# A change to a kernel

A Trainium2 kernel in raw Bass. Each change is traced through the code before it is run; then its result is given, and at the end why.

## The inputs

From the reference program:

~~~python
D_MODEL = 1024
BATCH = 1
SEQ = 1024
DEPTH = 1
DEC_BATCH = 8
DEC_SEQ = 8
PAST_LEN = 256
PAGE_SIZE = 128
ATT_WIDTH = D_MODEL // 2
SSM_WIDTH = D_MODEL - ATT_WIDTH
HEAD_DIM = 64
V_DIM = 2 * HEAD_DIM
N_HEADS = ATT_WIDTH // V_DIM
SSM_GROUP = 16
N_SSM_GROUPS = SSM_WIDTH // SSM_GROUP
SSM_STATE = 64
N_EXPERTS = 16
N_EXPERT_GROUPS = 4
EXPERTS_PER_GROUP = N_EXPERTS // N_EXPERT_GROUPS
TOP_K = 2
D_EXPERT = 512
Q_BLOCK = 128
DN_ALPHA = (2 * DEPTH) ** 0.25
DN_BETA = (8 * DEPTH) ** -0.25
LN_EPS = 1e-5
RMS_EPS = 1e-5
kernel_name = "hymba_s5_diffattn_moe_deepnorm_step"
~~~

The reference program's inputs, by name, type and shape:

~~~text
x_prompt: float32 [1, 1024, 1024]
x_sample: float32 [8, 8, 1024]
cache_k: float32 [1, 20, 128, 4, 128]
cache_v: float32 [1, 20, 128, 4, 128]
state_ssm_re: float32 [1, 8, 32, 64]
state_ssm_im: float32 [1, 8, 32, 64]
page_table: int32 [8, 2]
w_in: float32 [1, 1024, 2048]
w_out: float32 [1, 1024, 1024]
ln1_g: float32 [1, 1024]
ln1_b: float32 [1, 1024]
ln2_g: float32 [1, 1024]
ln2_b: float32 [1, 1024]
lambda_q1: float32 [1, 64]
lambda_k1: float32 [1, 64]
lambda_q2: float32 [1, 64]
lambda_k2: float32 [1, 64]
subln_g: float32 [1, 128]
ssm_lambda_re: float32 [1, 32, 64]
ssm_lambda_im: float32 [1, 32, 64]
ssm_log_dt: float32 [1, 32]
ssm_b_re: float32 [1, 32, 64, 16]
ssm_b_im: float32 [1, 32, 64, 16]
ssm_c_re: float32 [1, 32, 16, 64]
ssm_c_im: float32 [1, 32, 16, 64]
ssm_d: float32 [1, 512]
ssm_w_glu: float32 [1, 512, 512]
ssm_b_glu: float32 [1, 512]
router_w: float32 [1024, 16]
router_bias: float32 [16]
moe_w_gate: float32 [1, 16, 1024, 512]
moe_w_up: float32 [1, 16, 1024, 512]
moe_w_down: float32 [1, 16, 512, 1024]
~~~

## The kernel

This version passes the check below. Parts that the changes do not touch are left out, as marked.

~~~python
from contextlib import ExitStack
import numpy as np
import concourse.bass as bass
from concourse import mybir
F32 = mybir.dt.float32
I32 = mybir.dt.int32
F32R = mybir.dt.float32r
ALU = mybir.AluOpType
ACT = mybir.ActivationFunctionType
AX = mybir.AxisListType
P = 128
D = 1024
KD = D // P
SEQ = 1024
NB_DEC, T_DEC = 8, 8
NS = NB_DEC * T_DEC
N = SEQ + NS
QB = SEQ // P
NBLK = QB + 1
H = 4
DH = 64
W = 512
# ... lines 23 to 26 left out
L = 8
CH = SEQ // L
NC = CH + 1 + NB_DEC
G, GC, ST = 32, 16, 64
PR = G // 2
# ... lines 32 to 34 left out
NEG = -1.0e30
# ... lines 36 to 38 left out
SLOTB = 128
# ... lines 40 to 46 left out
def semaphores(nc, stage):
# ... lines 48 to 50 left out
    def sem(name):
        taken.append(nc.alloc_semaphore(name))
        return taken[-1]
# ... lines 54 to 56 left out
        self.eng, self.sem, self.n = eng, sem, 0
# ... lines 58 to 61 left out
def attend(nc, io, s):
    steps = [(h, i) for h in range(H) for i in range(QB)]
    with ExitStack() as c:
        sb = lambda n, sh, dt=F32: c.enter_context(nc.sbuf_tensor(n, sh, dt))
        sem = semaphores(nc, c)
        bias = sb("bias", [P, H, SEQ])
# ... lines 68 to 82 left out
        q_kept = [sem(f"q_kept{h}") for h in range(H)]
# ... lines 84 to 90 stand in the diff
        with nc.Block() as block:
            @block.sync
            def _(sp):
                for h in range(H):
                    sp.dma_start(qn[h][:, :], s.qd[:, h, :]).then_inc(q_in[h], 16)
                    sp.dma_start(bias[:, h, :], io["c_bias"][:, h, :]).then_inc(bias_in[h], 16)
                    if h == 0:
                        sp.dma_start(s.v[:, 0:QB, :], io["new_v_prompt"][0, 0].rearrange("(b p) h d -> p b (h d)", p=P)) \
                            .then_inc(v_in, 16)
                        sp.dma_start(s.v[0:NS, QB, :], io["new_v_sample"][0].rearrange("b t h d -> (b t) (h d)")) \
                            .then_inc(v_in, 16)
# ... lines 102 to 108 stand in the diff
                if i == 0:
# ... lines 110 to 239 left out
        src = io[cache][0].rearrange("n p h d -> n p (h d)")[bass.ds(page, 1), :, :]
# ... lines 241 to 244 left out
        sb = lambda n, sh, dt=F32: c.enter_context(nc.sbuf_tensor(n, sh, dt))
        sem = semaphores(nc, c)
# ... lines 247 to 250 left out
        two = sb("two", [P, NS])
# ... lines 252 to 361 left out
                    nc.vector.tensor_scalar(st[:, h, 1:2], st[:, h, 0:1], -1.0, None, ALU.mult).then_inc(m["negated"], 1)
# ... lines 363 to 433 left out
    lo = b0 * P + at
# ... lines 435 to 437 left out
    hi = NB_DEC * P - need
# ... lines 439 to 441 left out
        sb = lambda n, sh, dt=F32: c.enter_context(nc.sbuf_tensor(n, sh, dt))
        sem = semaphores(nc, c)
# ... lines 444 to 447 left out
        g_in, seq, rooted, scaled, turned, kept = (sem(n) for n in "hn_g hn_seq hn_root hn_scaled hn_turned hn_kept".split())
# ... lines 449 to 499 left out
QP = 4
NQ = PR // QP
# ... lines 502 to 509 stand in the diff
    return (cut(0, n), cut(n, 2 * n), cut(2 * n, 3 * n), cut(3 * n, 4 * n), cut(4 * n, 6 * n), cut(6 * n, 8 * n),
            qp[:, 8 * n:10 * n])
def project_scan(nc, io, s):
    spans = [(0, 384), (384, 384), (768, 320)]
    tiles = ([("u", t) for t in range(L)] + [("us", 0)] + [("v", t) for t in range(L)] + [("vs", 0)]
             + [("q", h, n) for h in range(H) for n in range(3)]
             + [("k", h, n) for h in range(H) for n in range(3)] + [("kn", b) for b in range(NBLK)])
    group_of = [{"u": 0, "us": 0, "v": 1, "vs": 1, "q": 2, "k": 3, "kn": 4}[t[0]] for t in tiles]
# ... lines 518 to 525 stand in the diff
        return spans[tiles[i][2]][1] if tiles[i][0] in ("q", "k") else W
# ... lines 527 to 530 left out
    with ExitStack() as c:
        sb = lambda n, sh, dt=F32: c.enter_context(nc.sbuf_tensor(n, sh, dt))
        sem = semaphores(nc, c)
        xT = [sb(f"xT{i}", [P, KD, N], F32R) for i in range(2)]
        wi = [sb(f"wi{i}", [P, KD, W], F32R) for i in range(2)]
        raw = sb("w_raw", [P, RING, W])
# ... lines 537 to 560 stand in the diff
        u1, u2, u3, u4 = (sb(f"u{n}", [P, QP, GC]) for n in range(4))
        g1, g2, g3, g4 = (sb(f"g{n}", [P, QP, GC]) for n in range(4))
        h0 = sb("h0", [P, 2, PR, NB_DEC])
        hn = sb("hn", [P, 2, PR, NB_DEC])
        fin = sb("fin", [P, 2, PR])
        par = sb("par", [P, 3, PR])
        cs = sb("cs", [P, 2, 2, PR])
        mg = sb("mg", [P, 2, PR])
# ... lines 569 to 575 stand in the diff
        x_in = [sem(f"x_in{i}") for i in range(2)]
        w_in = [sem(f"w_in{i}") for i in range(RING)]
        (xt_made, xt_high, xt_kept, w_free, w_high, w_split, tile_made, a_kept, id_in, lm_in, lm_sum, lm_exp, lam_seq) = (
# ... lines 579 to 596 stand in the diff
            eng.dma_start(raw[:, n % RING, :], wv[:, k, w_at[g]:w_at[g] + W]).then_inc(w_in[n % RING], 16)
        with nc.Block() as block:
            @block.sync
            def _(sp):
                def load_x(b):
                    if b >= 2:
                        sp.wait_ge(xt_made, b - 1)
                    src = io["x_prompt"][0].rearrange("(n t) d -> t n d", t=L)[b] if b < QB else \
# ... lines 605 to 609 left out
                def load_quarter(k):
                    if k >= 1:
                        sp.wait_ge(k_kept, k)
                        sp.wait_ge(ca_ready, k)
                    sp.dma_start(qp[:, :], io["l_qp"][:, k, :]).then_inc(qp_in, 16)
                def load_us8(k):
                    if k == 0:
# ... lines 617 to 622 stand in the diff
                    z = staged.index(i)
                    kind, r = tiles[i], tile_rows(i)
                    sp.wait_ge(a_kept, i + 1)
                    src = stg[0:r, z % 4, 0:tile_cols(i)]
# ... lines 627 to 630 left out
                    if kind[0] == "v":
                        dst = io["new_v_prompt"][0, 0].rearrange("(n t) h d -> t n (h d)", t=L)[kind[1]]
# ... lines 633 to 657 left out
                for i, kind in enumerate(tiles):
# ... lines 659 to 662 left out
                    if kind[0] not in "uk":
# ... lines 664 to 687 stand in the diff
            @block.tensor
            def _(pe):
# ... lines 690 to 730 left out
                flat = lambda t, q: t[:, q, :, :].rearrange("p b c -> p (b c)")
# ... lines 732 to 749 stand in the diff
                        if g % 4 == 3:
                            last.then_inc(u_made, 1)
                def turn_powers(k, half):
                    out = X[1 - half]
                    for j in range(2):
                        q = 2 * half + j
                        pe.transpose(out[:, 256 * j:256 * j + P], flat(pr, q), s.ident[:, :])
                        last = pe.transpose(out[:, 256 * j + P:256 * j + 2 * P], flat(pi, q), s.ident[:, :])
                    last.then_inc(vt_made, 1)
                def chunk_ends(k):
# ... lines 760 to 776 left out
                    for q in range(QP):
                        if q >= 2:
                            pe.wait_ge(t_kept, 2 * k + q - 1)
                        for r in range(2):
                            half = slice(ST * r, ST * r + ST)
                            pe.matmul(X[q][half, 0:NC], VT[:, q, 0, half], U[:, 2 * q + r, :], start=True, stop=True)
# ... lines 783 to 842 stand in the diff
                def powers_of_c(k):
                    q = slice(QP * k, QP * k + QP)
# ... lines 845 to 854 left out
                    pool.sem_inc(ca_ready, 1)
                def rotations(k):
                    q = slice(QP * k, QP * k + QP)
# ... lines 858 to 864 stand in the diff
                    ch(nc.gpsimd.tensor_copy(Ei[:, :, 1:2], cs[:, 1, 1, q].unsqueeze(2)))
# ... lines 866 to 875 left out
                for k in range(NQ):
                    if k >= 1:
                        rotations(k)
                    pool.wait_ge(qp_in, 16 * (k + 1))
                    ch(nc.gpsimd.tensor_scalar(cbi, cbi, -1.0, None, ALU.mult))
                    pool.sem_inc(negated, 1)
                    ch(nc.gpsimd.tensor_scalar(cim, cim, -1.0, None, ALU.mult))
# ... lines 883 to 889 stand in the diff
            @block.vector
            def _(dve):
                ch = Chain(dve, seq)
                ts, tt, stt = nc.vector.tensor_scalar, nc.vector.tensor_tensor, nc.vector.scalar_tensor_tensor
                def low_x(b):
                    dve.wait_ge(xt_high, b + 1)
                    r = rows(b)
                    for half in range(2):
                        src = bank[4 + 2 * (b % 2) + half][:, :].rearrange("p (k t) -> p k t", k=4)[:, :, 0:r]
# ... lines 899 to 954 left out
                def cmul(re_out, im_out, re, im, xr, xi):
                    tt(u1[:, :, :], re, wide(xr, GC), ALU.mult)
                    tt(u2[:, :, :], im, wide(xi, GC), ALU.mult)
                    tt(u3[:, :, :], im, wide(xr, GC), ALU.mult)
# ... lines 959 to 973 stand in the diff
                    dve.wait_ge(e_ready, k + 1)
                    dve.wait_ge(v_kept, QP * k + QP)
# ... lines 976 to 986 left out
                def states(k):
# ... lines 988 to 990 left out
                    ch(tt(V[:, 0, :, 1:CH + 1], w1, gr, ALU.subtract))
# ... lines 992 to 998 stand in the diff
                        dve.wait_ge(h_in, 32)
                    r8, i8 = wide(a8[:, 0, q], NB_DEC), wide(a8[:, 1, q], NB_DEC)
# ... lines 1001 to 1004 left out
                    ch(tt(hw[3], h0[:, 0, q, :], i8, ALU.mult))
                    tt(hw[0], hw[0], hw[1], ALU.subtract)
# ... lines 1007 to 1026 stand in the diff
                    if i + 1 < NBLK:
                        low_x(i + 1)
                    if i == 1:
                        angles_of_a()
# ... lines 1031 to 1039 stand in the diff
                    if i in at_A:
                        k = at_A.index(i)
                        dve.wait_ge(k_made, k + 1)
                        tt(kcol[:, :], X[0][:, 0:GQ * GC], kd, ALU.add).then_inc(k_kept, 1)
                    if i in at_B:
# ... lines 1045 to 1054 stand in the diff
                def high_x(b):
                    act.wait_ge(xt_made, b + 1)
                    r = rows(b)
                    for half in range(2):
                        src = bank[4 + 2 * (b % 2) + half][:, :].rearrange("p (k t) -> p k t", k=4)[:, :, 0:r]
# ... lines 1060 to 1089 left out
                def keep_powers(k, half):
                    act.wait_ge(vt_made, 2 * k + half + 1)
# ... lines 1092 to 1097 stand in the diff
                            .then_inc(u_kept, 1)
                def keep_chunk_ends(k):
                    keep_powers(k, 1)
                    act.wait_ge(us_made, k + 1)
                    copy(U[:, :, CH + 1:], X[1][:, 0:GQ * NB_DEC].rearrange("p (g n) -> p g n", g=GQ)).then_inc(us_kept, 1)
                    for half in range(2):
# ... lines 1104 to 1148 stand in the diff
                high_w(0)
                for i in range(len(tiles)):
# ... lines 1151 to 1155 left out
                    if i == 2:
                        act.wait_ge(angles, 1)
                        nc.scalar.activation(mg[:, 0, :], ld[:, :], ACT.Exp).then_inc(exps, 1)
                        nc.scalar.activation(mg[:, 1, :], ld[:, :], ACT.Exp, scale=float(L)).then_inc(exps, 1)
                        act.wait_ge(absd, 1)
                        act.wait_ge(zeroed, 1)
# ... lines 1162 to 1184 stand in the diff
    ch(nc.vector.bn_stats(st[0:n, 1, :], r[:, 512:D]))
# ... lines 1186 to 1189 left out
    ch(nc.vector.tensor_scalar(r, r, mv[0:n, 0:1], mv[0:n, 3:4], ALU.subtract, ALU.mult))
# ... lines 1191 to 1197 stand in the diff
        sem = semaphores(nc, c)
        wg = sb("wg", [P, W // P, W])
# ... lines 1200 to 1206 stand in the diff
        xT = [wg[:, 2 * k:2 * k + 2, :].rearrange("p a (k t) -> p (a k) t", t=P) for k in range(2)]
        lg, lb, xn0, xn1 = (s.raw[:, DOWN_AT + k * D:DOWN_AT + (k + 1) * D] for k in range(4))
        xn = [xn0, xn1]
        st, mv = sb("mst", [P, 2, 6]), sb("mmv", [P, 4])
        bk = [c.enter_context(nc.psum_tensor(f"pm{k}", [P, 512], F32)) for k in range(8)]
        wo_in = [sem(f"mi_wo{k}") for k in range(2)]
        w_high, w_split, a_high, a_split = (sem("mi_" + n) for n in "w_high w_split a_high a_split".split())
# ... lines 1214 to 1219 left out
        with nc.Block() as block:
# ... lines 1221 to 1248 left out
            def _(pe):
                pe.wait_ge(wg_in, 16)
                for i, (k, n) in enumerate(glu):
                    if i >= 4:
# ... lines 1253 to 1259 stand in the diff
                pe.wait_ge(tanhed, len(glu))
                pe.wait_ge(w_split, KD)
# ... lines 1262 to 1298 left out
            def _(pool):
                pool.wait_ge(b_in, 16)
                nc.gpsimd.tensor_scalar(bh[:, :], bh[:, :], 0.5, None, ALU.mult).then_inc(b_halved, 1)
            @block.vector
            def _(dve):
# ... lines 1304 to 1310 stand in the diff
                        nc.vector.tensor_tensor(wo[1][:, i, :], rr[i % 2][:, :], wo[0][:, i, :].bitcast(F32),
                                                ALU.subtract).then_inc(w_split, 1)
                def low_a(b):
# ... lines 1314 to 1323 stand in the diff
                ch = Chain(dve, seq)
                nc.vector.memset(s.lgt[:, QB, :], 0.0).then_inc(lgt_zeroed, 1)
# ... lines 1326 to 1347 left out
            def _(act):
                act.wait_ge(b_halved, 1)
                for i, (k, n) in enumerate(glu):
                    a, m = spans[n]
# ... lines 1352 to 1358 stand in the diff
                        nc.scalar.activation(wo[0][:, i, :], rr[i % 2][:, :], ACT.Copy).then_inc(w_high, 1)
                def high_a(b):
                    r = rows(b)
                    if b >= 2:
# ... lines 1363 to 1371 stand in the diff
                for b in range(NBLK):
# ... lines 1373 to 1390 left out
        sb = lambda n, sh, dt=F32: c.enter_context(nc.sbuf_tensor(n, sh, dt))
        sem = semaphores(nc, c)
        rb = sb("rb", [P, E])
        before = sb("before", [P, P])
# ... lines 1395 to 1398 left out
        same = sb("same", [P, 2 * NBLK, P])
        holds = sb("holds", [P, 2 * NBLK, NSB + 1])
        place, blk = sb("place", [P, 2, NBLK]), sb("blk", [P, 2, NBLK])
# ... lines 1402 to 1406 left out
        sc, sel, M, gate, rank, eq, slot, lo = (big("r_" + n) for n in "sc sel M gate rank eq slot lo".split())
        grp = lambda n: sb(n, [P, NBLK, EG])
        h1, h2, l1, l2, m1, m2, gs, ig, fg = (grp("r_" + n) for n in "h1 h2 l1 l2 m1 m2 gs ig fg".split())
        one = lambda n: sb(n, [P, NBLK])
# ... lines 1411 to 1416 left out
        (c_in, seq, tanhed, ones_set, m_ready, counted, slots_ready, placed) = (
            sem("ro_" + n) for n in "c_in seq tanhed ones m_ready counted slots placed".split())
# ... lines 1419 to 1571 left out
        sb = lambda n, sh, dt=F32: c.enter_context(nc.sbuf_tensor(n, sh, dt))
        sem = semaphores(nc, c)
# ... lines 1574 to 1823 left out
        sb = lambda n, sh, dt=F32: c.enter_context(nc.sbuf_tensor(n, sh, dt))
        sem = semaphores(nc, c)
# ... lines 1826 to 1832 left out
        bk = [c.enter_context(nc.psum_tensor(f"pc{k}", [P, D], F32)) for k in range(3)]
        st, mv = sb("cst", [P, 2, 6]), sb("cmv", [P, NBLK, 5])
        l_in, seq, diag_set, taken, var_ready, rooted, stats_ready, normalised, weighted, biased = (
            sem("co_" + n) for n in "l_in seq diag taken var rooted stats normalised weighted biased".split())
# ... lines 1837 to 1936 left out
    ident = np.eye(P, dtype=np.float32)
    slope = 2.0 ** (-8.0 * np.arange(1, H + 1, dtype=np.float32) / H)
    dist = np.arange(P)[:, None] - (np.arange(SEQ)[None, :] - (SEQ - P))
    bias = np.where(dist[:, None, :] >= 0, -slope[None, :, None] * dist[:, None, :], NEG)
    r = np.arange(P)
    seq, t = (r % NS) // T_DEC, r % T_DEC
    past = PAST + t[:, None] - np.arange(PAST)[None, :]
    new = t[:, None] - (np.arange(NS) % T_DEC)[None, :]
    same = seq[:, None] == (np.arange(NS) // T_DEC)[None, :]
    dist_s = np.concatenate([past, np.where(same, new, -1)], 1)
    bias_s = np.where(dist_s[:, None, :] >= 0, -slope[None, :, None] * dist_s[:, None, :], NEG)
    two = np.concatenate([np.eye(NS), np.eye(NS)], 0)
    sel = np.stack([r < NS, r >= NS], 1).astype(np.float32)
    f = lambda a: np.ascontiguousarray(a, dtype=np.float32)
    before = r[:, None] < r[None, :]
# ... lines 1952 to 1976 left out
    for ch in range(GC):
# ... lines 1978 to 1982 left out
def program(nc, io):
    s = Stage()
    with ExitStack() as c:
        sb = lambda n, sh, dt=F32: c.enter_context(nc.sbuf_tensor(n, sh, dt))
        s.identz = sb("identz", [P, 2 * P])
        s.ident = s.identz[:, 0:P]
# ... lines 1989 to 1996 left out
        s.x1d = nc.dram_tensor("x1d", [N, D], F32).ap()
# ... lines 1998 to 2013 stand in the diff
# ... lines 2014 to 2018 left out
        sb = lambda n, sh, dt=F32: c.enter_context(nc.sbuf_tensor(n, sh, dt))
# ... lines 2020 to 2042 left out
    io = {n: nc.dram_tensor("in_" + n, a.shape, mybir.dt.from_np(a.dtype), kind="ExternalInput").ap()
          for n, a in given.items()}
    for n, shape in _OUTS.items():
        io[n] = nc.dram_tensor("out_" + n, shape, F32, kind="ExternalOutput").ap()
# ... lines 2047 to 2053 left out
~~~

## The check

Each version is built for the chip and then run in the instruction-level simulator with its race detector on. The run must end, and the outputs must be finite and agree with the reference within bounds. A version can fail by a data race, a semaphore race, a deadlock, NaN or inf, wrong values, a read of memory that it has not written, or a refusal by the build. The simulator fills memory that was never written with NaN and refuses most reads of bytes that still belong to an earlier tile.

## Change 1, to the kernel above

~~~diff
--- before.py
+++ after.py
@@ -84,7 +84,7 @@
         qn = [s.aT[:, h, :] for h in range(H)]
         by_t = lambda ap: ap[:, 0:SEQ].rearrange("p (t n) -> p n t", n=P)
         by_n = lambda ap: ap[:, 0:SEQ].rearrange("p (n t) -> p n t", t=L)
-        tab_in, k_in, v_in = sem("tab_in"), sem("kc_in"), sem("v_in")
+        tab_in, k_in, v_in, g_in = sem("tab_in"), sem("kc_in"), sem("v_in"), sem("g_in")
         scored, biased, negated, exped = sem("scored"), sem("biased"), sem("negated"), sem("exped")
         mixed, turned, turned_kept, summed, out_kept, squared, r_seq = (sem(n) for n in (
             "mixed", "turned", "turned_kept", "summed", "out_kept", "squared", "r_seq"))
@@ -102,7 +102,9 @@
                 sp.dma_start(s.ptab[:, :], io["page_table"].rearrange("(o b) n -> o (b n)", o=1)).then_inc(tab_in, 16)
                 sp.wait_ge(tab_in, 16)
                 load_pages(sp, io, s, "cache_k", s.kc, k_in)
+                sp.dma_start(s.gT[:, :, :, :], s.gd.rearrange("(k p) t n -> p k (t n)", p=P)).then_inc(g_in, 16)
                 sp.wait_ge(k_in, 16 * NB_DEC * NPG)
+                sp.wait_ge(g_in, 16)
             def scores(pe, n):
                 h, i = steps[n]
                 nk = (i + 1) * P
@@ -502,8 +504,9 @@
 GQ = 2 * QP
 QPAR = 4 * QP * GC + 2 * QP * 2 * GC + GQ * GC
 RING = 5
-SLOTS = {"A": (8, 14, 21, 28), "B": (9, 15, 22, 30), "C": (10, 16, 23, 31), "Y": (12, 18, 26, 34),
-         "states": (11, 17, 23, 31), "powers": (12, 18, 26), "gelu": (35, 36, 37, 38, 39, 40)}
+SLOTS = {"A": (8, 14, 21, 29), "B": (10, 15, 22, 31), "load": (11, 17, 23), "Y": (12, 19, 27, 36),
+         "states": (11, 17, 24, 32), "powers": (12, 19, 26), "us8": (13, 20, 28)}
+YB = ((0, 3), (3, 6), (6, 8))
 def quarter_parts(qp):
     n = QP * GC
     cut = lambda a, b: qp[:, a:b].rearrange("p (q c) -> p q c", q=QP)
@@ -518,8 +521,7 @@
     last_of = [max(i for i, g in enumerate(group_of) if g == k) for k in range(4)]
     w_at = (0, 3 * W, W, 2 * W)
     staged = [i for i, t in enumerate(tiles) if t[0] not in "uk"]
-    at_A, at_B, at_C, at_Y = SLOTS["A"], SLOTS["B"], SLOTS["C"], SLOTS["Y"]
-    gelu_at = {i: (2 * n, 2 * n + 1) if n < 5 else (2 * n,) for n, i in enumerate(SLOTS["gelu"])}
+    at_A, at_B, at_Y = SLOTS["A"], SLOTS["B"], SLOTS["Y"]
     def tile_rows(i):
         return NS if tiles[i][0] in ("us", "vs") else rows(tiles[i][1]) if tiles[i][0] == "kn" else P
     def tile_cols(i):
@@ -537,24 +539,22 @@
         uc = sb("uc", [P, G, L, GC])
         stg = sb("stg", [P, 4, W])
         xn = [stg[:, 2 * i:2 * i + 2, :].rearrange("p a w -> p (a w)") for i in range(2)]
-        place = s.gT[:, :, :].rearrange("p h n -> p (h n)")
+        place = sb("tables", [P, 4096])
         T = place[:, 0:1024].rearrange("p (g m) -> p g m", g=GQ)
         VT = place[:, 1024:2048].rearrange("p (q z m) -> p q z m", q=QP, z=2)
         CA = place[:, 2048:3072].rearrange("p (z q t c) -> p z q t c", z=2, q=QP, t=L)
         Er, Ei = (place[:, 3072 + 512 * z:3584 + 512 * z].rearrange("p (q j) -> p q j", q=QP) for z in range(2))
-        pool_ = sb("arena", [P, 4096])
-        work = [pool_[:, 512 * n:512 * n + 512].rearrange("p (q j) -> p q j", q=QP) for n in range(4)]
-        pr, pi = (pool_[:, 2048 + 512 * z:2560 + 512 * z].rearrange("p (q b c) -> p q b c", q=QP, b=L) for z in range(2))
-        us8 = pool_[0:NB_DEC, 3072:4096].rearrange("p (g t c) -> p g t c", g=GQ, t=L)
-        ty, tz, tw, gl = ([pool_[:, 1024 * n + 512 * j:1024 * n + 512 * j + 512] for j in range(2)] for n in range(4))
+        arena = sb("arena", [P, 3072 + GQ * NC])
+        work = [arena[:, 512 * n:512 * n + 512].rearrange("p (q j) -> p q j", q=QP) for n in range(4)]
+        pr, pi = (arena[:, 2048 + 512 * z:2560 + 512 * z].rearrange("p (q b c) -> p q b c", q=QP, b=L) for z in range(2))
+        us8 = arena[0:NB_DEC, 3072:4096].rearrange("p (g t c) -> p g t c", g=GQ, t=L)
+        ty = arena[:, 3072:].rearrange("p (g n) -> p g n", g=GQ)
         U = sb("U", [P, GQ, NC])
         V = sb("V", [P, 2, QP, NC])
-        shared = sb("shared", [P, GQ * L * GC])
-        ys8 = shared[0:NB_DEC, :].rearrange("p (g t c) -> p g t c", g=GQ, t=L)
+        shared = sb("shared", [P, 384])
         lmv = shared[:, 0:4 * DH].rearrange("p (n d) -> p n d", n=4)
         th, kk, rr, ra = (shared[:, 256 + 2 * PR * n:256 + 2 * PR * (n + 1)].rearrange("p (z q) -> p z q", z=2)
                           for n in range(4))
-        ust = raw[0:NS, 0, :]
         qp = sb("qp", [P, QPAR])
         bre, bim, cre, cim, cbr, cbi, kd = quarter_parts(qp)
         kcol = sb("kcol", [P, GQ * GC])
@@ -569,7 +569,7 @@
         a8 = sb("a8", [P, 2, PR])
         dt_, ld = sb("dt_", [P, PR]), sb("ld", [P, PR])
         ar, ai, nr, den, t1, t2, cr, ci = (sb("z" + n, [P, PR]) for n in "ar ai nr den t1 t2 cr ci".split())
-        half_pi = sb("half_pi", [P, 1])
+        half_pi, zero8 = sb("half_pi", [P, 1]), sb("zero8", [P, GQ])
         lms, lme = sb("lms", [P, 2]), sb("lme", [P, 2])
         bank = [c.enter_context(nc.psum_tensor(f"pa{i}", [P, 512], F32)) for i in range(8)]
         X = bank[4:8]
@@ -579,18 +579,15 @@
             sem(n) for n in "xt_made xt_high xt_kept w_free w_high w_split tile_made a_kept id_in lm_in lm_sum lm_exp "
                             "lam_seq".split())
         sent = [sem(f"stg_sent{i}") for i in range(4)]
-        (par_in, qp_in, e_ready, h_in, us_in, ys_sent, us_back, out_sent, seq, cseq, dts, angles, exps, absd, sines, zeroed, a_ready,
-         b_ready, negated, ca_ready, k_made, k_kept, vt_made, vt_kept, u_made, u_kept, us_made, us_kept, t_made, t_kept,
-         v_made, v_kept, hs_ready, hn_ready, ys_made, ys_kept, yp_made, yp_kept, squared, cubed, tanhed, gelued, turned,
-         g_kept) = (sem("sc_" + n) for n in (
-            "par_in qp_in e_ready h_in us_in ys_sent us_back out_sent seq cseq dts angles exps absd sines zeroed a_ready b_ready "
-            "negated ca_ready k_made k_kept vt_made vt_kept u_made u_kept us_made us_kept t_made t_kept v_made v_kept "
-            "hs_ready hn_ready ys_made ys_kept yp_made yp_kept squared cubed tanhed gelued turned g_kept").split())
+        (par_in, qp_in, e_ready, h_in, us_in, g_sent, out_sent, seq, cseq, dts, angles, exps, absd, sines, zeroed,
+         a_ready, b_ready, negated, ca_ready, k_made, k_kept, vt_made, vt_kept, u_made, u_kept, us_made, us_kept, t_made,
+         t_kept, v_made, v_kept, hs_ready, y_made, squared, cubed, tanhed, gelued) = (sem("sc_" + n) for n in (
+            "par_in qp_in e_ready h_in us_in g_sent out_sent seq cseq dts angles exps absd sines zeroed "
+            "a_ready b_ready negated ca_ready k_made k_kept vt_made vt_kept u_made u_kept us_made us_kept t_made "
+            "t_kept v_made v_kept hs_ready y_made squared cubed tanhed gelued").split())
         gc = lambda ap: ap.rearrange("p (g c) -> p g c", g=G)
-        cell = lambda n: uc[:, :, n, :] if n < L else gc(ust[:, :])
-        rows_of = lambda n: P if n < L else NS
         usd = s.usd.rearrange("(b g t) c -> b g t c", b=NB_DEC, g=G)
-        ysd = s.ysd.rearrange("(b g t) c -> b g t c", b=NB_DEC, g=G)
+        ybank = lambda j: X[1 + j][:, 0:(YB[j][1] - YB[j][0]) * NC].rearrange("p (g n) -> p g n", n=NC)
         wv = io["w_in"][0].rearrange("(p k) n -> p k n", k=KD)
         def load_chunk(eng, n):
             g, k = divmod(n, KD)
@@ -617,6 +614,7 @@
                         sp.wait_ge(sent[0], 16 * T_DEC)
                     else:
                         sp.wait_ge(us_made, k)
+                        sp.wait_ge(gelued, 3 * k)
                     sp.dma_start(us8, usd[:, GQ * k:GQ * k + GQ, :, :].rearrange("b g t c -> b (g t c)")) \
                         .then_inc(us_in, 16)
                 def store(i):
@@ -664,24 +662,21 @@
                         store(i)
                     if i == staged[0]:
                         load_us8(0)
-                    if i in at_B[0:NQ - 1]:
-                        load_us8(at_B.index(i) + 1)
-                    if i in at_C:
-                        k = at_C.index(i)
-                        sp.wait_ge(ys_kept, 2 * k + 2)
-                        sp.dma_start(ysd[:, GQ * k:GQ * k + GQ, :, :].rearrange("b g t c -> b (g t c)"),
-                                     ys8[:, :, :, :].rearrange("b g t c -> b (g t c)")) \
-                            .then_inc(ys_sent, 16)
-                        if k + 1 < NQ:
-                            load_quarter(k + 1)
-                    if i == at_Y[NQ - 1]:
-                        sp.wait_ge(ys_sent, 16 * NQ)
-                        sp.wait_ge(w_split, 4 * KD)
-                        for t in range(T_DEC):
-                            sp.dma_start(gc(ust[t:NS:T_DEC, :]), ysd[:, :, t, :]).then_inc(us_back, 16)
-                        sp.wait_ge(hn_ready, NQ)
-                        sp.dma_start(io["h_prompt"], fin[:, :, :]).then_inc(out_sent, 16)
-                        sp.dma_start(io["h_sample"], hn[:, :, :, :]).then_inc(out_sent, 16)
+                    if i in SLOTS["us8"]:
+                        load_us8(SLOTS["us8"].index(i) + 1)
+                    if i in SLOTS["load"]:
+                        load_quarter(SLOTS["load"].index(i) + 1)
+                    if i - 1 in at_Y:
+                        k = at_Y.index(i - 1)
+                        sp.wait_ge(gelued, 3 * k + 3)
+                        for t in range(L):
+                            dst = s.gd[GQ * GC * k:GQ * GC * (k + 1), t, :].rearrange("(g c) n -> c g n", g=GQ)
+                            sp.dma_start(dst, U[t * GC:(t + 1) * GC, :, :]).then_inc(g_sent, 16)
+                        if k == NQ - 1:
+                            sp.wait_ge(hs_ready, NQ)
+                            sp.dma_start(io["h_prompt"], fin[:, :, :]).then_inc(out_sent, 16)
+                            sp.dma_start(io["h_sample"], hn[:, :, :, :]).then_inc(out_sent, 16)
+                sp.wait_ge(g_sent, 16 * L * NQ)
                 sp.wait_ge(out_sent, 32)
                 for j in range(4):
                     sp.wait_ge(sent[j], sum(loads_of(z) for z in range(j, len(staged), 4)))
@@ -732,18 +727,16 @@
                 def kernels_and_inputs(k):
                     pe.wait_ge(b_ready, k + 1)
                     pe.wait_ge(negated, k + 1)
-                    if k >= 1:
-                        pe.wait_ge(ys_kept, 2 * k)
                     for q in range(QP):
                         out = X[0][:, q * 2 * GC:(q + 1) * 2 * GC]
                         pe.matmul(out, flat(pr, q), cbr[:, q, :], start=True, stop=False)
                         last = pe.matmul(out, flat(pi, q), cbi[:, q, :], start=False, stop=True)
                     last.then_inc(k_made, 1)
-                    turn_powers(k, 0)
                     if k == 0:
                         pe.wait_ge(a_kept, L)
                     else:
-                        pe.wait_ge(yp_kept, 2 * k)
+                        pe.wait_ge(gelued, 3 * k)
+                    turn_powers(k, 0)
                     for g in range(GQ):
                         src = uc[:, GQ * k + g, :, :].rearrange("p t c -> p (t c)")
                         last = pe.transpose(X[2 + g // 4][:, (g % 4) * P:(g % 4 + 1) * P], src, s.ident[:, :])
@@ -783,60 +776,34 @@
                             last = pe.matmul(X[q][half, 256:256 + NC], VT[:, q, 1, half], U[:, 2 * q + r, :],
                                              start=True, stop=True)
                         last.then_inc(v_made, 1)
-                def outputs(k, sampled):
-                    if sampled:
-                        pe.wait_ge(ca_ready, k + 1)
-                        if k == 0:
-                            pe.wait_ge(h_in, 32)
-                    else:
-                        pe.wait_ge(hs_ready, k + 1)
-                    m = NB_DEC if sampled else P
-                    cols = slice(CH + 1, CH + 1 + NB_DEC) if sampled else slice(0, CH)
-                    for p in range(2):
-                        b = p if sampled else 2 + p
-                        pe.wait_ge(v_kept, QP * k + b + 1)
-                        r = slice(ST * p, ST * p + ST)
-                        for q in range(QP):
-                            g, out = 2 * q + p, X[b][0:m, q * P:(q + 1) * P]
-                            hr, hi = (h0[r, z, QP * k + q, :] if sampled else V[r, z, q, 0:CH] for z in range(2))
+                def outputs(k):
+                    pe.wait_ge(hs_ready, k + 1)
+                    pe.wait_ge(ca_ready, k + 1)
+                    for j, (a, b) in enumerate(YB):
+                        for g in range(a, b):
+                            q, r = g // 2, slice(ST * (g % 2), ST * (g % 2) + ST)
+                            out = ybank(j)[:, g - a, :]
                             car, cai = (CA[r, z, q, :, :].rearrange("p t c -> p (t c)") for z in range(2))
-                            pe.matmul(out, U[:, g, cols], T[:, g, :], start=True, stop=False)
-                            pe.matmul(out, hr, car, start=False, stop=False)
-                            last = pe.matmul(out, hi, cai, start=False, stop=True)
-                        last.then_inc(ys_made if sampled else yp_made, 1)
-                def turn_gelu(n):
-                    m = rows_of(n)
-                    pe.wait_ge(gelued, n + 1)
-                    if n >= 4:
-                        pe.wait_ge(g_kept, n - 3)
-                    elif n < 2:
-                        pe.wait_ge(ys_kept, 2 * NQ)
-                    else:
-                        pe.wait_ge(yp_kept, 2 * NQ)
-                    for k in range(4):
-                        last = pe.transpose(X[n % 4][:, k * P:k * P + m], gl[n % 2][0:m, k * P:(k + 1) * P],
-                                            s.ident[0:m, 0:m])
-                    last.then_inc(turned, 1)
+                            pe.matmul(out, T[:, g, :], U[:, g, :], start=True, stop=False)
+                            pe.matmul(out, car, V[r, 0, q, :], start=False, stop=False)
+                            last = pe.matmul(out, cai, V[r, 1, q, :], start=False, stop=True)
+                        last.then_inc(y_made, 1)
                 turn(0)
                 for i in range(len(tiles)):
                     if i + 1 < NBLK:
                         turn(i + 1)
                     tile(i)
                     if i in at_Y:
-                        outputs(at_Y.index(i), False)
+                        outputs(at_Y.index(i))
                     if i in at_A:
                         kernels_and_inputs(at_A.index(i))
                     if i in at_B:
                         chunk_ends(at_B.index(i))
-                    if i in at_C:
-                        outputs(at_C.index(i), True)
-                    for n in gelu_at.get(i, ()):
-                        if 2 <= n <= L + 2:
-                            turn_gelu(n - 2)
             @block.gpsimd
             def _(pool):
                 nc.gpsimd.memset(half_pi[:, :], TWO_PI / 4).then_inc(zeroed, 1)
                 nc.gpsimd.memset(U[:, :, CH:CH + 1], 0.0).then_inc(zeroed, 1)
+                nc.gpsimd.memset(zero8[:, :], 0.0).then_inc(zeroed, 1)
                 nc.gpsimd.memset(s.identz[:, P:2 * P], 0.0).then_inc(zeroed, 1)
                 ch = Chain(pool, cseq)
                 tt = nc.gpsimd.tensor_tensor
@@ -858,7 +825,7 @@
                     if k == 0:
                         pool.wait_ge(sines, 2)
                     else:
-                        pool.wait_ge(hn_ready, k)
+                        pool.wait_ge(hs_ready, k)
                     nc.gpsimd.memset(Er[:, :, 0:1], 1.0)
                     nc.gpsimd.memset(Ei[:, :, 0:1], 0.0)
                     nc.gpsimd.tensor_copy(Er[:, :, 1:2], cs[:, 0, 1, q].unsqueeze(2))
@@ -883,7 +850,7 @@
                     if k == 0:
                         pool.wait_ge(a_ready, 1)
                     else:
-                        pool.wait_ge(yp_made, 2 * k)
+                        pool.wait_ge(y_made, 3 * k)
                     powers_of_c(k)
                     if k == 0:
                         rotations(0)
@@ -959,15 +926,18 @@
                     ch(tt(u4[:, :, :], re, wide(xi, GC), ALU.mult))
                     tt(re_out, u1[:, :, :], u2[:, :, :], ALU.subtract)
                     ch(tt(im_out, u3[:, :, :], u4[:, :, :], ALU.add))
-                def powers_of_b(k):
+                def powers_of_b(k, some):
                     q = slice(QP * k, QP * k + QP)
-                    dve.wait_ge(qp_in, 16 * (k + 1))
-                    if k >= 1:
-                        dve.wait_ge(vt_made, 2 * k)
-                    cmul(pr[:, :, L - 1, :], pi[:, :, L - 1, :], bre, bim, cr[:, q], ci[:, q])
-                    for b in range(L - 2, -1, -1):
-                        cmul(pr[:, :, b, :], pi[:, :, b, :], pr[:, :, b + 1, :], pi[:, :, b + 1, :], ar[:, q], ai[:, q])
-                    dve.sem_inc(b_ready, 1)
+                    for b in some:
+                        if b == L - 1:
+                            dve.wait_ge(qp_in, 16 * (k + 1))
+                            if k >= 1:
+                                dve.wait_ge(vt_made, 2 * k)
+                            cmul(pr[:, :, b, :], pi[:, :, b, :], bre, bim, cr[:, q], ci[:, q])
+                        else:
+                            cmul(pr[:, :, b, :], pi[:, :, b, :], pr[:, :, b + 1, :], pi[:, :, b + 1, :], ar[:, q], ai[:, q])
+                        if b == 0:
+                            dve.sem_inc(b_ready, 1)
                 w1, w2, gr, gi = work
                 vr, vi = (V[:, z, :, 0:CH] for z in range(2))
                 def scan(k):
@@ -992,7 +962,6 @@
                     tt(w1, Er, gi, ALU.mult)
                     ch(tt(gr, Ei, w2, ALU.mult))
                     ch(tt(V[:, 1, :, 1:CH + 1], w1, gr, ALU.add))
-                    dve.sem_inc(hs_ready, 1)
                     q = slice(QP * k, QP * k + QP)
                     nc.vector.tensor_copy(fin[:, :, q], V[:, :, :, CH])
                     if k == 0:
@@ -1007,20 +976,15 @@
                     ch(tt(hw[2], hw[2], hw[3], ALU.add))
                     tt(hn[:, 0, q, :], hw[0], V[:, 0, :, CH + 1:], ALU.add)
                     ch(tt(hn[:, 1, q, :], hw[2], V[:, 1, :, CH + 1:], ALU.add))
-                    dve.sem_inc(hn_ready, 1)
-                def gelu(n):
-                    if n <= L:
-                        m = rows_of(n)
-                        dve.wait_ge(squared, n + 1)
-                        if n >= 2:
-                            dve.wait_ge(tanhed, n - 1)
-                        stt(gc(tz[n % 2])[0:m], gc(ty[n % 2])[0:m], 1.0, cell(n), ALU.add, ALU.mult).then_inc(cubed, 1)
-                    if 1 <= n <= L + 1:
-                        o, m = n - 1, rows_of(n - 1)
-                        dve.wait_ge(tanhed, o + 1)
-                        if o >= 2:
-                            dve.wait_ge(turned, o - 1)
-                        stt(gc(gl[o % 2])[0:m], gc(tw[o % 2])[0:m], 1.0, cell(o), ALU.add, ALU.mult).then_inc(gelued, 1)
+                    ch(nc.vector.tensor_copy(V[:, :, :, CH + 1:], h0[:, :, q, :]))
+                    dve.sem_inc(hs_ready, 1)
+                def gelu(k):
+                    for j, (a, b) in enumerate(YB):
+                        dve.wait_ge(squared, 3 * k + j + 1)
+                        stt(ty[:, a:b, :], ty[:, a:b, :], 1.0, ybank(j), ALU.add, ALU.mult).then_inc(cubed, 1)
+                    for j, (a, b) in enumerate(YB):
+                        dve.wait_ge(tanhed, 3 * k + j + 1)
+                        stt(U[:, a:b, :], ty[:, a:b, :], 1.0, ybank(j), ALU.add, ALU.mult).then_inc(gelued, 1)
                 low_x(0)
                 low_w(0)
                 for i in range(len(tiles)):
@@ -1031,9 +995,10 @@
                     if i == 3:
                         factors()
                     if i == 4:
-                        dve.wait_ge(zeroed, 3)
-                        powers_of_b(0)
-                    if i == 7:
+                        dve.wait_ge(zeroed, 4)
+                    if 4 <= i < 8:
+                        powers_of_b(0, (L - 1 - 2 * (i - 4), L - 2 - 2 * (i - 4)))
+                    if i == 20:
                         minus_lambda()
                     if i in last_of[0:3]:
                         low_w(last_of.index(i) + 1)
@@ -1045,10 +1010,10 @@
                         scan(at_B.index(i))
                     if i in SLOTS["states"]:
                         states(SLOTS["states"].index(i))
+                    if i in at_Y:
+                        gelu(at_Y.index(i))
                     if i in SLOTS["powers"]:
-                        powers_of_b(SLOTS["powers"].index(i) + 1)
-                    for n in gelu_at.get(i, ()):
-                        gelu(n)
+                        powers_of_b(SLOTS["powers"].index(i) + 1, range(L - 1, -1, -1))
             @block.scalar
             def _(act):
                 copy = lambda o, a, **kw: nc.scalar.activation(o, a, ACT.Copy, **kw)
@@ -1092,6 +1057,9 @@
                     dst = VT[:, 2 * half:2 * half + 2, :, :].rearrange("p q z m -> p (q z m)")
                     copy(dst, X[1 - half][:, :]).then_inc(vt_kept, 1)
                 def keep_inputs(k):
+                    if k >= 1:
+                        act.wait_ge(g_sent, 16 * L * k)
+                        nc.scalar.activation(U[:, :, CH], zero8[:, :], ACT.Copy)
                     for half in range(2):
                         act.wait_ge(u_made, 2 * k + half + 1)
                         copy(U[:, 4 * half:4 * half + 4, 0:CH], X[2 + half][:, :].rearrange("p (g n) -> p g n", g=4)) \
@@ -1104,45 +1072,18 @@
                         act.wait_ge(t_made, 2 * k + half + 1)
                         dst = T[:, :, 4 * half * GC:4 * (half + 1) * GC].rearrange("p g (t c) -> p t g c", c=GC)
                         copy(dst, X[2 + half][:, :].rearrange("p (t g c) -> p t g c", t=4, g=GQ)).then_inc(t_kept, 1)
-                    if k >= 1:
-                        act.wait_ge(hn_ready, k)
                     for q in range(QP):
                         act.wait_ge(v_made, QP * k + q + 1)
                         copy(V[:, :, q, :], X[q][:, :].rearrange("p (z j) -> p z j", z=2)[:, :, 0:NC]).then_inc(v_kept, 1)
-                def keep_outputs(k, sampled):
-                    if sampled and k >= 1:
-                        act.wait_ge(ys_sent, 16 * k)
-                    for p in range(2):
-                        act.wait_ge(ys_made if sampled else yp_made, 2 * k + p + 1)
-                        dst = ys8[:, p:GQ:2, :, :] if sampled else uc[:, GQ * k + p:GQ * k + GQ:2, :, :]
-                        src = X[p if sampled else 2 + p][0:NB_DEC if sampled else P, :]
-                        copy(dst.rearrange("p g t c -> p g (t c)"), src.rearrange("p (g n) -> p g n", g=4)) \
-                            .then_inc(ys_kept if sampled else yp_kept, 1)
-                def gelu(n):
-                    if n == 0:
-                        act.wait_ge(yp_kept, 2 * NQ)
-                        act.wait_ge(hn_ready, NQ)
-                    if n <= L:
-                        m = rows_of(n)
-                        if n == L:
-                            act.wait_ge(us_back, 16 * T_DEC)
-                        if n >= 2:
-                            act.wait_ge(cubed, n - 1)
-                        nc.scalar.activation(gc(ty[n % 2])[0:m], cell(n), ACT.Square, scale=0.044715 ** 0.5) \
+                def gelu(k):
+                    for j, (a, b) in enumerate(YB):
+                        act.wait_ge(y_made, 3 * k + j + 1)
+                        nc.scalar.activation(ty[:, a:b, :], ybank(j), ACT.Square, scale=0.044715 ** 0.5) \
                             .then_inc(squared, 1)
-                    if 1 <= n <= L + 1:
-                        o, m = n - 1, rows_of(n - 1)
-                        act.wait_ge(cubed, o + 1)
-                        if o >= 2:
-                            act.wait_ge(gelued, o - 1)
-                        nc.scalar.activation(tw[o % 2][0:m, :], tz[o % 2][0:m, :], ACT.Tanh,
-                                             scale=0.7978845608028654).then_inc(tanhed, 1)
-                    if n >= 2:
-                        o, m = n - 2, rows_of(n - 2)
-                        act.wait_ge(turned, o + 1)
-                        src = X[o % 4][:, :].rearrange("p (k j) -> p k j", k=4)[:, :, 0:m]
-                        dst = s.gT[:, :, o:SEQ:L] if o < L else s.gT[:, :, SEQ:N]
-                        copy(dst, src, scale=0.25).then_inc(g_kept, 1)
+                    for j, (a, b) in enumerate(YB):
+                        act.wait_ge(cubed, 3 * k + j + 1)
+                        nc.scalar.activation(ty[:, a:b, :], ty[:, a:b, :], ACT.Tanh, scale=0.7978845608028654) \
+                            .then_inc(tanhed, 1)
                 for n in range(RING):
                     load_chunk(act, n)
                 high_x(0)
@@ -1162,23 +1103,19 @@
                         nc.scalar.activation(cs[:, 1, :, :], rr[:, :, :], ACT.Sin).then_inc(sines, 1)
                         nc.scalar.activation(cs[:, 0, :, :], ra[:, :, :], ACT.Sin, scale=-1.0, bias=half_pi[:, 0:1]) \
                             .then_inc(sines, 1)
-                    if i == 7:
+                    if i == 20:
                         act.wait_ge(lm_sum, 1)
                         nc.scalar.activation(lme[:, :], lms[:, :], ACT.Exp).then_inc(lm_exp, 1)
                     if i in last_of[0:3]:
                         high_w(last_of.index(i) + 1)
                     empty(i)
                     if i in at_Y:
-                        keep_outputs(at_Y.index(i), False)
+                        gelu(at_Y.index(i))
                     if i in at_A:
                         keep_powers(at_A.index(i), 0)
                         keep_inputs(at_A.index(i))
                     if i in at_B:
                         keep_chunk_ends(at_B.index(i))
-                    if i in at_C:
-                        keep_outputs(at_C.index(i), True)
-                    for n in gelu_at.get(i, ()):
-                        gelu(n)
 def layer_norm(ch, nc, r, out, g, b, st, mv, root):
     n = r.shape[0]
     nc.vector.bn_stats(st[0:n, 0, :], r[:, 0:512])
@@ -1191,7 +1128,7 @@
     ch(nc.vector.tensor_tensor(r, r, g[0:n, :], ALU.mult))
     return nc.vector.tensor_tensor(out, r, b[0:n, :], ALU.add)
 def mix(nc, io, s):
-    spans = [(0, 384), (384, 352), (736, 352)]
+    spans = [(0, 366), (366, 365), (731, 365)]
     glu = [(k, n) for k in range(W // P) for n in range(3)]
     with ExitStack() as c:
         sb = lambda n, sh, dt=F32: c.enter_context(nc.sbuf_tensor(n, sh, dt))
@@ -1200,7 +1137,11 @@
         wo = [sb(f"wo{k}", [P, KD, D], F32R) for k in range(2)]
         wr = sb("wr", [P, KD, E])
         bh = sb("bh", [P, W // P])
-        sT = sb("sT", [P, W // P, N])
+        sT = sb("sT", [P, W // P, L * NC])
+        gT = s.gT[:, :, :, :].rearrange("p k t n -> p k (t n)")
+        def s_block(b):
+            by_n = sT[:, :, :].rearrange("p k (t n) -> p k n t", t=L)
+            return by_n[:, :, P // L * b:P // L * (b + 1), :] if b < QB else by_n[:, :, CH + 1:, :]
         ap = [[sb(f"ap{k}{j}", [P, KD, P], F32R) for k in range(2)] for j in range(2)]
         tg = [sb(f"tg{k}", [P, 512]) for k in range(2)]
         rr = [sb(f"mr{k}", [P, D]) for k in range(2)]
@@ -1253,7 +1194,7 @@
                         pe.wait_ge(tanhed, i - 3)
                     a, m = spans[n]
                     for j in range(W // P):
-                        last = pe.matmul(bk[i % 4][:, 0:m], wg[:, j, k * P:(k + 1) * P], s.gT[:, j, a:a + m],
+                        last = pe.matmul(bk[i % 4][:, 0:m], wg[:, j, k * P:(k + 1) * P], gT[:, j, a:a + m],
                                          start=(j == 0), stop=(j == W // P - 1))
                     last.then_inc(z_made, 1)
                 pe.wait_ge(s_made, len(glu))
@@ -1304,7 +1245,7 @@
                 for i, (k, n) in enumerate(glu):
                     a, m = spans[n]
                     dve.wait_ge(tanhed, i + 1)
-                    nc.vector.scalar_tensor_tensor(sT[:, k, a:a + m], tg[i % 2][:, 0:m], 1.0, s.gT[:, k, a:a + m],
+                    nc.vector.scalar_tensor_tensor(sT[:, k, a:a + m], tg[i % 2][:, 0:m], 1.0, gT[:, k, a:a + m],
                                                    ALU.add, ALU.mult).then_inc(s_made, 1)
                     if i < KD:
                         dve.wait_ge(w_high, i + 1)
@@ -1314,10 +1255,12 @@
                     r = rows(b)
                     dve.wait_ge(a_high, b + 1)
                     hi, lo = ap[b % 2]
-                    for n, src in enumerate((s.aT, sT)):
-                        ks = slice(4 * n, 4 * n + 4)
-                        last = nc.vector.tensor_tensor(lo[:, ks, 0:r], src[:, :, b * P:b * P + r],
-                                                       hi[:, ks, 0:r].bitcast(F32), ALU.subtract)
+                    nc.vector.tensor_tensor(lo[:, 0:4, 0:r], s.aT[:, :, b * P:b * P + r], hi[:, 0:4, 0:r].bitcast(F32),
+                                            ALU.subtract)
+                    for k in range(W // P):
+                        dst, high = (part[:, 4 + k, 0:r].rearrange("p (n t) -> p n t", t=L) for part in (lo, hi))
+                        last = nc.vector.scalar_tensor_tensor(dst, s_block(b)[:, k, :, :], 0.25, high.bitcast(F32),
+                                                              ALU.mult, ALU.subtract)
                     last.then_inc(a_split, 1)
                 low_a(0)
                 low_a(1)
@@ -1352,7 +1295,7 @@
                     act.wait_ge(z_made, i + 1)
                     if i >= 2:
                         act.wait_ge(s_made, i - 1)
-                    nc.scalar.activation(tg[i % 2][:, 0:m], bk[i % 4][:, 0:m], ACT.Tanh, bias=bh[:, k:k + 1]) \
+                    nc.scalar.activation(tg[i % 2][:, 0:m], bk[i % 4][:, 0:m], ACT.Tanh, bias=bh[:, k:k + 1], scale=0.25) \
                         .then_inc(tanhed, 1)
                     if i < KD:
                         act.wait_ge(wo_in[i % 2], 16 * (i // 2 + 1))
@@ -1363,9 +1306,10 @@
                         act.wait_ge(m_made, b - 1)
                     else:
                         act.wait_ge(s_made, len(glu))
-                    for n, src in enumerate((s.aT, sT)):
-                        last = nc.scalar.activation(ap[b % 2][0][:, 4 * n:4 * n + 4, 0:r], src[:, :, b * P:b * P + r],
-                                                    ACT.Copy)
+                    nc.scalar.activation(ap[b % 2][0][:, 0:4, 0:r], s.aT[:, :, b * P:b * P + r], ACT.Copy)
+                    for k in range(W // P):
+                        last = nc.scalar.activation(ap[b % 2][0][:, 4 + k, 0:r].rearrange("p (n t) -> p n t", t=L),
+                                                    s_block(b)[:, k, :, :], ACT.Copy, scale=0.25)
                     last.then_inc(a_high, 1)
                 high_a(0)
                 high_a(1)
@@ -1998,16 +1942,16 @@
         s.yd = nc.dram_tensor("yd", [NSB * SLOTB, D], F32).ap()
         s.qd = nc.dram_tensor("qd", [P, H, N], F32).ap()
         s.usd = nc.dram_tensor("usd", [NB_DEC * G * T_DEC, GC], F32).ap()
-        s.ysd = nc.dram_tensor("ysd", [NB_DEC * G * T_DEC, GC], F32).ap()
+        s.gd = nc.dram_tensor("gd", [W, L, NC], F32).ap()
         s.nlam = sb("nlam", [P, 1])
         with ExitStack() as w:
             with ExitStack() as m:
                 sm = lambda n, sh, dt=F32: m.enter_context(nc.sbuf_tensor(n, sh, dt))
-                s.gT = sm("gT", [P, H, N])
                 with ExitStack() as t:
                     s.kT = t.enter_context(nc.sbuf_tensor("kT", [P, H, N], F32, side="right"))
                     project_scan(nc, io, s)
                     s.aT = sm("aT", [P, H, N])
+                    s.gT = sm("gT", [P, W // P, L, NC])
                     attention(nc, io, s)
                 s.raw = w.enter_context(nc.sbuf_tensor("raw", [P, WCOLS], F32, side="right"))
                 mix(nc, io, s)
~~~

### Trace

1. Hunks in order.
   - `attend`: new `g_in`; one DMA from `s.gd` into `s.gT`.
   - `SLOTS`: `C` and `gelu` go, `load` and `us8` come, others shift; `YB` added.
   - Allocations: `place` becomes its own 4096-column tensor, the arena grows to 3072+8·137 = 4168, `shared` shrinks 1024→384, `zero8` is new; the `ys*`, `yp*`, `hn_ready` and `turned` semaphores are dropped; `g_sent` and `y_made` are new.
   - SP: us8 loads, quarter loads and stores of U to `gd`.
   - PE: `kernels_and_inputs` waits; `outputs` transposed into X[1..3].
   - Pool: the `zero8` memset, and waits renamed.
   - DVE: split `powers_of_b`, sample columns of V replaced by h0, `gelu(k)`.
   - ACT: `keep_inputs`, `gelu(k)`.
   - `mix`: spans, chunk-ordered gT/sT, factor 0.25.
   - `program`: `gd` replaces `ysd`; gT is allocated later.

2. Space. In the scan, tables +16384 B, arena +288, `zero8` +32, `shared` −2560, and gT's 4·1088·4 = 17408 no longer live: net −3264 B. In attention, gT is 4·8·137·4 = 17536, so +128. In mix, gT and sT give +256 together. The full totals cannot be formed; growth is small. `shared` needs 256+4·32 = 384, which it has.

3. `gT` load. The destination is [128,4,8,137] and the source is [128,4,1096]: does rank matter? The retained `sp.dma_start(us8, usd[...].rearrange("b g t c -> b (g t c)"))` already pairs a 4-D destination with a 2-D source in the passing code. Element counts agree at 4384 per partition. `gd` is written for all 512·8·137 elements: four quarters, eight t, 16·8·137 each. `sp.wait_ge(g_sent, 16 * L * NQ)` ends the writer; `sp.wait_ge(g_in, 16)` ends the reader's load.

4. `outputs` arithmetic. The old form was U as lhsT and T as rhs; the new one gives T.T@U, [128 (t,c), 137]. `YB` fills 3·137 = 411 or 2·137 = 274 columns, within 512. Sample columns need h0 as state: `tensor_copy(V[:, :, :, CH + 1:], h0[:, :, q, :])` is [128,2,4,8] on both sides, and runs after the chained `hn` add that reads those V columns. Column 128 yields finite junk that nothing selects later.

5. PSUM accumulation and row tiles in `outputs`. Each group runs start, middle, stop before the next start in the bank, so a later start clears only bits of finished sums. Even g uses rows 0-63 for CA/V, odd g rows 64-127, now in one bank, where the old code split them by bank. The Trainium skill's PSUM page says two writes from different row tiles into one bank × quadrant can collide. Between `cai` of g and `car` of g+1 stands `pe.matmul(out, T[:, g, :], ...)` over all 128 rows. The old code also alternated a full-row matmul with a half-row one in one bank. So the two halves are never adjacent; matmuls start and complete in program order.

6. X banks across quarters. X[0]: the wait on `ys_kept` before `kernels_and_inputs(k)` is gone. Its last contents are V's sums, copied under `v_kept`; DVE waits `v_kept` in scan before `hs_ready`, and PE waited `hs_ready` k in outputs(k-1), at tile 12 before tile 14. X[1..3]: `pe.wait_ge(gelued, 3 * k)` now precedes `turn_powers`, so all second reads by DVE have ended. ACT and DVE on one bank: DVE waits `squared` 3k+j+1 before reading bank j, and ACT's tanh touches only SBUF.

7. `ty` versus `us8`, both arena from 3072. us8(k) load waits `gelued` 3k, so ty is dead. PE reads us8 before `us_made`; ACT's Square waits `y_made`, later on PE. For k=1: load at SP tile 13, chunk_ends at 15, Square at 19. Ordered.

8. U's life. ACT writes it in `keep_inputs(k)` after `g_sent` ≥ 128k; SP has then issued exactly 128k worth, because batch k needs `gelued` 3k+3, which comes later. No mixed increments can meet the wait. DVE writes U in its second loop after all three `squared`, hence after all `y_made`. Column 128 is rezeroed from `zero8`. Is that memset ordered with ACT, which waits only `zeroed` 1 at tile 2? DVE waits `zeroed` 4 at tile 4, then `b_ready` → PE → `vt_made` → ACT. Ordered.

9. T, CA, V reuse. T and V are rewritten by ACT only after `t_made`/`v_made`, which follow outputs(k-1) on PE. CA is rewritten after `y_made` 3k. Er/Ei are rewritten after `hs_ready` k, later than their readers in `states`. `pr/pi`: `vt_made` 2k is kept at b = 7; the k=0 slices (7,6),(5,4),(3,2),(1,0) cover all eight.

10. Quarter loads. `load_quarter` at 11, 17, 23 no longer follows `ys_kept`. Printed qp readers: `cbr/cbi` (before `k_made`), `kd` (`k_kept`), `bre/bim` (before `b_ready`), and the C parts (`ca_ready`). Both waits remain. Parts of `chunk_ends` are left out; no printed line there names qp.

11. Deadlock, quarter 1. DVE gelu(0) at 12 needs ACT at 12, which needs PE outputs(0) at 12, which needs DVE states(0) at 11. DVE then runs powers(1) at 12, needing `qp_in` 32 from SP at 11, which needs `k_kept` 1 (tile 8) and `ca_ready` 1. SP at 13 waits `gelued` 3; ACT at 14 waits `g_sent` 128; SP's store(13) needs `a_kept` 14, which precedes it. Middle: SP at 17 waits `ca_ready` 2, from Pool after `y_made` 3. Powers(3) at DVE 26 needs load at 23, which needs `ca_ready` 3 from `y_made` 6 (tile 19). Last: Y at 36, store at 37 of 51 tiles. `minus_lambda` and its exp both sit at 20, DVE's sum first. No cycle.

12. GELU scale. U = (tanh+1)·y = 2·gelu; the old gT was 0.25 of that. The tanh in mix takes `scale=0.25` with bias unscaled, matching old z; sT is 4 times the old one; `high_a` copies by 0.25 and `low_a` forms 0.25·s − high. Each `scalar_tensor_tensor` has at most one PSUM tensor input.

13. Index order in mix. Token 128b+r is chunk 16b+r//8, t = r%8. `s_block` slices n = 16b..16b+15 and orders (n,t); samples are n = 129..136. The destination splits r as (n t). Spans 366+365+365 = 1096.

14. Weighing: no printed line leaves an access unordered, a cycle or a wrong factor. The riskiest new access is the two row halves sharing a bank, closed by the full-row `T[:, g, :]` matmul between them; next are the qp reload against unprinted readers and a few hundred bytes of space. The forecast is that it passes.

Verdict before the run: it passes the check (chance of passing: 76 in 100).

### Result

The version failed with a data race.

~~~text
PsumBankConflict: PSUM bank conflict (core 0): PE WRITE(pa5) and the earlier PE WRITE(pa5) both use PSUM bank 5, partitions 0-31, and nothing orders them: the earlier instruction is PE instruction #443 and engine PE is only synchronized with PE instructions through #392. PSUM collision: two Tensor Engine matmuls from different row tiles (stationary operands at SBUF partitions 0 and 64, tiling mode 64x128) write the same PSUM bank quadrant (partitions 0-127 and 0-127) without ordering. The PE array runs different row tiles of one tiling mode concurrently; on trn2 this is NRT error 1004 (PSUM_COLLISION) at 4 or more fp32 columns per matmul and silently wrong sums at 1-2 columns.
Prior Instruction I-778 :  PE Matmult out=[dt.float32@pa5_set:[[512, 128], [1, 137]]] in=[dt.float32@V_set+548:[[1096, 64], [1, 137]], dt.float32@tables_set+2560:[[4096, 64], [1, 128]]] start_tensor_calc=False stop_tensor_calc=True tile_size=(64, 128) tile_position=(0, 0) 
Current Instruction I-780 :  PE Matmult out=[dt.float32@pa5_set+137:[[512, 128], [1, 137]]] in=[dt.float32@V_set+70144:[[1096, 64], [1, 137]], dt.float32@tables_set+264192:[[4096, 64], [1, 128]]] start_tensor_calc=False stop_tensor_calc=False tile_size=(64, 128) tile_position=(64, 0) 
~~~

## Trying a fix

The message names two writes of `pa5`, which is `X[1]`. I-778 is group 0's `cai` matmul at columns 0-136, rows 0-63; I-780 is group 1's `car` matmul at columns 137-273, rows 64-127. PE is synchronized with itself only through #392, before #443. `outputs` walks `for g in range(a, b)`, so row halves alternate inside one bank; the old code kept each half in its own bank. The full-row `T[:, g, :]` matmul between them is no wait, so step 5's closure fails. All three banks alternate so. One half needs four groups, 548 columns, more than a bank, so banks by half would need a fourth and other counts. A repair must order the halves: run every even group, then wait for their completion before the odd ones.

~~~diff
--- before.py
+++ after.py
@@ -588,4 +588,5 @@
         gc = lambda ap: ap.rearrange("p (g c) -> p g c", g=G)
         usd = s.usd.rearrange("(b g t) c -> b g t c", b=NB_DEC, g=G)
+        y_half = sem("sc_y_half")
         ybank = lambda j: X[1 + j][:, 0:(YB[j][1] - YB[j][0]) * NC].rearrange("p (g n) -> p g n", n=NC)
         wv = io["w_in"][0].rearrange("(p k) n -> p k n", k=KD)
@@ -780,13 +781,21 @@
                     pe.wait_ge(hs_ready, k + 1)
                     pe.wait_ge(ca_ready, k + 1)
-                    for j, (a, b) in enumerate(YB):
-                        for g in range(a, b):
-                            q, r = g // 2, slice(ST * (g % 2), ST * (g % 2) + ST)
-                            out = ybank(j)[:, g - a, :]
-                            car, cai = (CA[r, z, q, :, :].rearrange("p t c -> p (t c)") for z in range(2))
-                            pe.matmul(out, T[:, g, :], U[:, g, :], start=True, stop=False)
-                            pe.matmul(out, car, V[r, 0, q, :], start=False, stop=False)
-                            last = pe.matmul(out, cai, V[r, 1, q, :], start=False, stop=True)
-                        last.then_inc(y_made, 1)
+                    for p in range(2):
+                        r = slice(ST * p, ST * p + ST)
+                        for j, (a, b) in enumerate(YB):
+                            for g in range(a, b):
+                                if g % 2 != p:
+                                    continue
+                                q = g // 2
+                                out = ybank(j)[:, g - a, :]
+                                car, cai = (CA[r, z, q, :, :].rearrange("p t c -> p (t c)") for z in range(2))
+                                pe.matmul(out, T[:, g, :], U[:, g, :], start=True, stop=False)
+                                pe.matmul(out, car, V[r, 0, q, :], start=False, stop=False)
+                                last = pe.matmul(out, cai, V[r, 1, q, :], start=False, stop=True)
+                            if p == 1:
+                                last.then_inc(y_made, 1)
+                        if p == 0:
+                            last.then_inc(y_half, 1)
+                            pe.wait_ge(y_half, k + 1)
                 turn(0)
                 for i in range(len(tiles)):
~~~

Group 6's last matmul raises `y_half`, and PE waits for it, so all lower-half writes end before the first upper-half write. Every bank of `YB` holds an odd group, so `y_made` still rises three times a quarter and only after its bank is full. Each sum remains start to stop without interruption. One semaphore is added where several were dropped. The main risk is a second fault later in the run, in the reused buffers or in `mix`. Chance of passing: 80 in 100.

The patched version passed the check.

The pass confirms that one `y_half` wait per quarter orders the row halves in all three banks, with `y_made` still rising three times; the patched version was not run on a chip. The patch cures the fault. With it, bank 0 of `YB` is released to ACT after five groups instead of three. The words "A repair must order the halves" are too strong: `X = bank[4:8]` has a fourth bank, so two banks for each half would also keep the row tiles apart. That repair needs other counts and waits.

## Why change 1 failed

The rule comes from the message and the Trainium skill's PSUM page: different row tiles may not write one bank and quadrant at the same time, and software must synchronize them. Before the change, `b = p if sampled else 2 + p` gave each row half its own bank within a pass. On a chip such a collision is error 1004; whether the full-row matmul in between would avert it was not run, so the harm there is unclear.

The trace in hindsight. Step 5 found the exact place and named the collision rule, then closed it with "So the two halves are never adjacent; matmuls start and complete in program order." Completion in order does not exclude overlap: the Trainium skill's TensorE page shows different row tiles running concurrently, about 4 ns apart at the start, while still completing in order. No wait stood inside the loop over g.

Its comparison with the old code was true but proved nothing here. Step 5 even states that the old code split the halves by bank, yet took the full-row matmul to stand in for the lost split. Step 14 then named the right risk and closed it with the same matmul, so its statement that "no printed line leaves an access unordered" is false.

Steps 6, 8 and 11, on the reuse of banks, the life of U and the absence of a cycle, hold; the patched version keeps their waits and passed.

To carry over. When a change alters which matmul outputs share a PSUM bank, or the order of their matmuls, list the start partitions of the stationary operands per bank and quadrant. Writes from different row tiles of one tiling mode into one bank and quadrant need a wait between them on the completion of the earlier one, or an explicit drain; program order or a full-row matmul in between does not satisfy the checker.
